# A change to a kernel

A Trainium2 kernel in raw Bass. Each change is traced through the code before it is run; then its result is given, and at the end why.

## The inputs

From the reference program:

~~~python
D_MODEL = 1024
BATCH = 1
SEQ = 512
DEPTH = 1
D_MIX = D_MODEL
D_REC = D_MIX // 2
D_ATT = D_MIX - D_REC
N_LRU_BLOCKS = 8
LRU_BLOCK = D_REC // N_LRU_BLOCKS
LRU_C = 8.0
CONV_WIDTH = 4
HEAD_DIM = 64
N_HEADS = D_ATT // HEAD_DIM
DILATED_PATTERNS = ((128, 1), (512, 4), (2048, 16))
ROPE_THETA = 10000.0
NORM_EPS = 1e-6
NEG_INF = -1e30
D_IN_PROJ = 2 * D_REC + 4 * D_ATT
SPLIT_IDX = (D_REC, 2 * D_REC, 2 * D_REC + D_ATT, 2 * D_REC + 2 * D_ATT, 2 * D_REC + 3 * D_ATT)
GRID_W = 64
CTX_LEN = 256
N_BRANCH = 3
BRANCH_WIDTH = D_MODEL // 2
POOL_WINDOWS = (2, 4, 8, 16)
POOL_GROUPS = len(POOL_WINDOWS)
POOL_GROUP_DIM = BRANCH_WIDTH // POOL_GROUPS
DIFF_HEAD_DIM = 64
DIFF_HEADS = BRANCH_WIDTH // (2 * DIFF_HEAD_DIM)
DIFF_V_DIM = 2 * DIFF_HEAD_DIM
DIFF_QK_WIDTH = DIFF_HEADS * 2 * DIFF_HEAD_DIM
DIFF_V_WIDTH = DIFF_HEADS * DIFF_V_DIM
ROPE_AXIS_FREQS = DIFF_HEAD_DIM // 4
Q_BLOCK = 128
RWKV_HEAD = 64
RWKV_HEADS = BRANCH_WIDTH // RWKV_HEAD
DECAY_LORA = 64
def setup_inputs(seed=0):
    out = dict(first_inputs(seed))
    for name, value in second_inputs(seed + 1).items():
        if name != "x":
            out[name + "_2"] = value
    return out
def setup_inputs(seed=0):
    import zlib
    import numpy as np
    out = dict(_drawn_inputs(seed))
    spreads = {}
    factors = {'conv_b': 3.531,
     'b_rg_a': 8.0,
     'b_rg_x': 8.0,
     'norm1_g_2': 4.24,
     'norm2_g_2': 3.234,
     'pool_scale_2': 3.405,
     'q_norm_g_2': 8.0,
     'k_norm_g_2': 8.0,
     'lambda_qk_2': 4.548,
     'subln_g_2': 27.596,
     'decay_w2_2': 6.55,
     'aaa_a0_2': 2.711,
     'aaa_a2_2': 3.628,
     'k_k_2': 22.417,
     'k_a_2': 3.399,
     'gn_w_2': 43.028,
     'gn_b_2': 64.0}
    for name, (base, spread) in spreads.items():
        noise = np.random.default_rng([zlib.crc32(name.encode()), seed]).standard_normal(out[name].shape)
        drawn = base * np.exp(spread * noise) if base else spread * noise
        out[name] = jnp.asarray(drawn.astype(out[name].dtype))
    for name, factor in factors.items():
        out[name] = (out[name] * factor).astype(out[name].dtype)
    return out
~~~

## The kernel

This version passes the check below. Parts that the changes do not touch are left out, as marked.

~~~python
import math
from contextlib import ExitStack
import numpy as np
import concourse.bass as bass
from concourse import mybir
F = mybir.dt.float32
I32 = mybir.dt.int32
U32 = mybir.dt.uint32
ALU = mybir.AluOpType
ACT = mybir.ActivationFunctionType
AX = mybir.AxisListType.X
D = 1024
S = 512
CTX = 256
NP = 16
NO = 8
# ... lines 17 to 21 left out
NCOL = 53100
# ... lines 23 to 62 left out
    def up(self, *name):
        self.n += 16
        self.at[name] = self.n
        return self.sem, 16
    def __getitem__(self, name):
        return self.sem, self.at.get(name if isinstance(name, tuple) else (name,), 0)
class Line:
# ... lines 70 to 74 left out
    def wait_ge(self, *tokens):
        for sem, value in tokens:
            if value > self.seen.get(id(sem), 0):
                self.seen[id(sem)] = value
                self.e.wait_ge(sem, value)
    def then_inc(self, *name):
        if not self.chain:
            self.ins.then_inc(self.sem, 1)
            self.n += 1
        assert self.dry or self.at[name] == self.n, name
        assert not self.dry or name not in self.at, name
        self.at[name] = self.n
        return self
    def mark(self, *name):
        self.at[name] = self.n
# ... lines 90 to 103 left out
    def dma(self, out, in_, signal, by_element=False):
        if by_element:
            self.e.dma_start(out, in_, allow_slow_non_contiguous=True).then_inc(*signal)
        else:
            self.e.dma_start(out, in_).then_inc(*signal)
    def gather(self, out, src, idx, signal):
        self.e.indirect_dma_start(out, None, src, bass.IndirectOffsetOnAxis(ap=idx, axis=0), bounds_check=S - 1, oob_is_err=False).then_inc(*signal)
# ... lines 111 to 113 left out
    def tt(self, out, a, b, op):
        self.begins()
        return self.ends(self.e.tensor_tensor(out, a, b, op))
    def ts(self, out, a, s1, s2, op0, op1=None):
        self.begins()
        if s2 is None:
            return self.ends(self.e.tensor_scalar(out, a, s1, None, op0))
        return self.ends(self.e.tensor_scalar(out, a, s1, s2, op0, op1))
# ... lines 122 to 130 left out
    def zero(self, out, value=0.0):
        self.begins()
        return self.ends(self.e.memset(out, value))
# ... lines 134 to 151 left out
    def act(self, out, a, func, **kw):
        self.begins()
        return self.ends(self.e.activation(out, a, func, **kw))
    def mm(self, out, lhs, rhs, start, stop):
        return self.ends(self.e.matmul(out, lhs, rhs, start=start, stop=stop))
    def tr(self, out, a, ident):
        return self.ends(self.e.transpose(out, a, ident))
# ... lines 159 to 194 left out
    def __init__(self, tile, n, top=0):
        self.t, self.n, self.top = tile, n, top
    def get(self, w, dt=None, **dims):
        a = self.t[:, self.top:self.top + w]
        self.top += w
        assert self.top <= self.n, (self.top, self.n)
        if dt is not None:
            a = a.bitcast(dt)
        if dims:
            names = " ".join(dims)
            a = a.rearrange(f"p ({names}) -> p {names}", **dims)
        return a
# ... lines 207 to 222 left out
class Stream:
    def __init__(self, bufs, counts, order):
        self.bufs, self.counts = bufs, counts
        self.slot = {c: n % len(bufs) for n, c in enumerate(order)}
        self.before = {c: order[n - len(bufs)] for n, c in enumerate(order) if n >= len(bufs)}
    def buf(self, c):
        return self.bufs[self.slot[c]]
    def count(self, c):
        return self.counts[self.slot[c]]
    def landed(self, c):
        return self.count(c)["w", c]
MAIN_CHUNKS = [0, 1, 2, 3, 6, 7, 8, 9, 10, 11, 4, 5, *range(14, 24), 12, 13, 24, 25, *range(26, 34), *range(40, 45)]
# ... lines 235 to 246 left out
def build(nc, T_):
# ... lines 248 to 255 left out
    fd = internal("fd", (S, D))
    out_rows = T_["out"].rearrange("o s d -> (o s) d")
    out_d = T_["out"].rearrange("o (t p) d -> p (o t) d", p=128)
    x_in = T_["x"].rearrange("o (t p) d -> p (o t) d", p=128)
    ctx_in = T_["ctx_2"].rearrange("o (t p) d -> p (o t) d", p=128)
    fdv = fd.rearrange("(t p) d -> p t d", p=128)
    ctx = ExitStack()
    with ctx:
        A_ = ctx.enter_context(nc.sbuf_tensor("arena", [128, NCOL], F))
        PSUM = ctx.enter_context(nc.psum_tensor("psum", [128, 8, 512], F))
        def sem(n):
            return ctx.enter_context(nc.semaphore(n))
        T, V, A, G, Y = Line(sem("s_pe"), False), Line(sem("s_dve"), True), Line(sem("s_act"), True), \
            Line(sem("s_pool"), True), Line(sem("s_sp"), False)
        ps = Psum(PSUM)
        counts = []
        def dma(name):
            counts.append(Count(sem("d_" + name)))
            return counts[-1]
        d_par, d_cst, d_x, d_bias, d_lnc, d_pos, d_wbd, d_na = [
            dma(n) for n in ("par", "cst", "x", "bias", "lnc", "pos", "wbd", "na")]
        d_mod = [dma(f"mod{i}") for i in range(3)]
        d_g1, d_n1, d_n3, d_tb, d_xd, d_br, d_rw, d_gn = [
            dma(n) for n in ("g1", "n1", "n3", "tb", "xd", "br", "rw", "gn")]
        d_xb, d_re0, d_re1, d_rt, d_fd, d_rc, d_out = [
            dma(n) for n in ("xb", "re0", "re1", "rt", "fd", "rc", "out")]
        d_wh = [[dma(f"wh{n}{i}") for i in range(2)] for n in range(2)]
        d_xg, d_yo = [dma("xg0"), dma("xg1")], [dma("yo0"), dma("yo1")]
        d_xgo, d_yoo = [dma("xgo0"), dma("xgo1")], [dma("yoo0"), dma("yoo1")]
        d_sp, d_kr, d_gw = [dma(f"sp{i}") for i in range(3)], [dma("kr0"), dma("kr1")], [dma(f"gw{i}") for i in range(3)]
        d_b4 = [dma("b40"), dma("b41")]
        d_gs, d_gl = dma("gs"), [dma(f"gl{i}") for i in range(8)]
        ar = Arena(A_, NCOL)
        wbufs = [ar.get(4096) for _ in range(3)]
        W = Stream(wbufs, [dma(f"w{i}") for i in range(3)], MAIN_CHUNKS)
        cst, par, eps = ar.get(NCONST), ar.get(NPARAM), ar.get(4)
        cs, lamc, iov, iovn = ar.get(256, k=8, v=32), ar.get(1), ar.get(16, I32), ar.get(1, I32)
        C = {n: cst[:, a:b] for n, (a, b) in CONSTS.items()}
        P = {n: par[:, a:b] for n, (a, b) in COLS.items()}
        ident, ones = C["ident"], C["ones"]
        mark0 = ar.top
        X, HT = ar.get(4096, t=4, d=1024), ar.get(4096, k=8, s=512)
        base = ar.top
        r0 = ar.get(4096)
        sg = r0[:, 0:24]
        bias = ar.get(14 * 128)
# ... lines 302 to 304 left out
        ht1 = [r0[:, 1024 * i:1024 * (i + 1)] for i in range(4)]
        XA, XC = ar.get(2064, m=4, s=516), ar.get(2048, m=4, s=512)
        dead = Arena(A_, 0, ar.top)
# ... lines 308 to 324 left out
        ar.top = base + 2048
        small = ar.get(64)
        mark2 = ar.top
# ... lines 328 to 342 left out
        ar.top = mark2
# ... lines 344 to 354 left out
        ar.top = mark4
# ... lines 356 to 364 left out
        class Rec:
            def __init__(self, d):
# ... lines 367 to 372 left out
                tt, ti, xb = g_(512, h=8, n=64), g_(512), g_(512)
# ... lines 374 to 392 left out
            def part(self, t, n, c):
                return (R[:, :, 128 * (c - 2):128 * (c - 1)], K[:, :, c4(c)], KK[:, :, c4(c)])[t] if n == 0 else self.own[t]
        c4 = lambda n: slice(128 * n, 128 * n + 128)
        recs = [Rec(d) for d in range(2)]
        GO, GP3 = ar.get(512), [ar.get(512, k=4, n=128) for _ in range(3)]
        b01_top = mark2 + 10240 + SMALL + 8192
        assert b01_top >= mark4
        ar.top = b01_top
        B01, MG = ar.get(4096, b=2, m=4, s=512), ar.get(4096, m=8, s=512)
        gt = [HT[:, i, :] for i in range(8)]
        early = W.buf(42)[:, 0:2048].rearrange("p (m s) -> p m s", m=4)
        br = [early, B01[:, 1], B2]
        ar.top = mark2 + 10240
# ... lines 406 to 413 left out
        grp, sm_, pg, dif, exd, g1_, g2_ = [ar.get(4) for _ in range(7)]
        gex = ar.get(16, t=4, e=4)
        OVi, OVx, cnt, ov, o1, onesr = [ar.get(32) for _ in range(6)]
        EID, EB = ar.get(16), ar.get(32)
        SUM = ar.get(160, t=5, e=32)
        TOK, IDX = ar.get(4, I32), ar.get(NB, I32)
        keep = ar.top
# ... lines 421 to 453 stand in the diff
        wk = lambda c: W.buf(c).rearrange("p (k n) -> p k n", k=8)
        wq = lambda c: W.buf(c).rearrange("p (k n) -> p k n", k=4)
        q4 = lambda b: b.rearrange("p (q s) -> p q s", q=4)
        def load(c):
            if c in W.before:
                Y.wait_ge(T["w", W.before[c]])
            Y.dma(W.buf(c), T_["w"][c], W.count(c).up("w", c))
# ... lines 461 to 464 left out
        def modulation_row(j):
            T.wait_ge(V["cs"], W.landed(j), *ps.take(ALL8, "mr", j))
            modulation_blocks(ps["mr", j], wk(j), range(8))
            T.then_inc("w", j)
        def modulation_columns(j):
            T.wait_ge(A["mr", j], d_cst["cst"], *ps.take(ALL8, "mc", j))
            T.tr(ps["mc", j][:, 0:128], mrow[j % 3], ident)
            T.then_inc("mc", j)
        def turn8(name, n, h, ring):
            for half in range(2):
                T.wait_ge(*ps.take(ring, name, n, half))
# ... lines 476 to 478 left out
                T.then_inc(name, n, half)
        def turn8_act(name, n, dst, i):
            A.wait_ge(T[name, n, 0])
            A.act(dst[:, 0:4, c4(i)], q4(ps[name, n, 0]), ACT.Copy).then_inc(name, n, 0)
            ps.free(A.last(), name, n, 0)
        def turn8_dve(name, n, dst, i):
            V.wait_ge(T[name, n, 1])
            V.cp(dst[:, 4:8, c4(i)], q4(ps[name, n, 1])).then_inc(name, n, 1)
# ... lines 487 to 507 left out
        def pre_scalar():
            def row(j):
# ... lines 510 to 512 left out
                A.act(mrow[j % 3], ps["mr", j][:, 0:128], ACT.Copy).then_inc("mr", j)
# ... lines 514 to 522 left out
            A.act(small1[:, 12:16], small1[:, 0:4], ACT.Sqrt, bias=eps[:, 0:1], scale=1.0 / D).then_inc("sq1")
# ... lines 524 to 533 left out
        def pre_vector():
# ... lines 535 to 541 left out
            V.zero(eps[:, 2:3], value=0.0).then_inc("eps")
# ... lines 543 to 549 left out
            for i in range(4):
                V.ts(ht1[i], X[:, i, :], small1[:, 24 + i:25 + i], None, ALU.mult).then_inc("n1", i)
# ... lines 552 to 571 left out
        def proj1_tensor():
# ... lines 573 to 578 left out
            for t, (c, m) in enumerate(PROJ1):
                T.wait_ge(W.landed(c), *ps.take(ALL8, "p1", c, m))
# ... lines 581 to 592 left out
        def proj1_scalar():
# ... lines 594 to 598 left out
            for t, (c, m) in enumerate(PROJ1):
# ... lines 600 to 602 left out
                if c == 6:
                    A.act(XA[:, m, 4:516], b, ACT.Copy).then_inc("xa", m)
# ... lines 605 to 607 left out
                elif c == 10:
                    A.wait_ge(V["yan"])
                    A.act(VN[:, m, :], b, ACT.Copy).then_inc("v1", m)
# ... lines 611 to 663 left out
        def ada_tensor(j, q, ring):
            c = ada_chunk(j)
            if q == 0:
                T.wait_ge(W.landed(c), *ps.take(ring, "ada", j))
# ... lines 668 to 670 left out
        def ada_vector(j):
            V.wait_ge(T["w", ada_chunk(j)], d_bias["bias"])
# ... lines 673 to 676 left out
            V.tt(mrow[j % 3], ps["ada", j][:, 0:128], bias[:, c4(j - 4)], ALU.add).then_inc("ada", j)
# ... lines 678 to 707 left out
        def lru_scalar(t):
            m = t - 1
            if 0 <= m < 4:
# ... lines 711 to 717 left out
                A.act(s_, r_, ACT.Tanh, scale=lw[6][:, m:m + 1]).then_inc("th", m)
# ... lines 719 to 723 left out
            if t == 8:
                A.wait_ge(V["ya", 3])
                for m in range(4):
                    A.act(squares[m], XC[:, m, :], ACT.Square).then_inc("rsq", m)
            if t == 10:
                A.wait_ge(T["rs"])
                A.act(norm, ps["rs"], ACT.Sqrt, bias=eps[:, 0:1], scale=1.0 / 512).then_inc("rsr")
# ... lines 731 to 813 left out
        def att_scalar():
            for x in range(len(IT1) + 3):
# ... lines 816 to 824 left out
                if 0 <= x - 2 < len(IT1):
# ... lines 826 to 829 left out
                    A.act(PTb[(x - 2) % 2][:, 0:n], ps["pt1", x - 2][:, 0:n], ACT.Copy).then_inc("pt1", x - 2)
                    ps.free(A.last(), "pt1", x - 2)
                if 0 <= x - 3 < len(IT1) and IT1[x - 3][1] == 7:
# ... lines 833 to 835 left out
                    A.act(st1[:, 44 + i:45 + i], st1[:, 40 + i:41 + i], ACT.Sqrt, bias=eps[:, 0:1],
                          scale=1.0 / 512).then_inc("yr", i)
        def att_gated_vector(i):
            V.wait_ge(T["yt", i])
            V.cp(YBT[:, :, c4(i)], q4(ps["yt", i])).then_inc("ybt", i)
# ... lines 841 to 875 left out
        def out1_sync():
# ... lines 877 to 879 left out
            Y.wait_ge(T["pv1", 31], V["yb", 3], V["yan"], A["yr", 3], *mods_stored(9))
# ... lines 881 to 894 left out
        def out1_tensor():
            T.wait_ge(V["yan"])
            for i in range(4):
                if i == 1:
                    att_gated_tensor(3)
                for hf in range(2):
                    T.wait_ge(W.landed(12 + hf), V["ybt", i], *ps.take(ALL8, "mix", i, hf))
# ... lines 902 to 913 left out
            T.wait_ge(W.landed(26), A["f2", 2, 0], V["f2", 2, 1], *ps.take(ALL8, "p2", "pool", 0))
# ... lines 915 to 921 left out
        def out1_scalar():
            def rms(x, n):
                A.act(sq2, x, ACT.Square, accum_out=nst[:, n:n + 1])
                A.act(nst[:, 16 + n:17 + n], nst[:, n:n + 1], ACT.Sqrt, bias=eps[:, 0:1], scale=1.0 / D).then_inc("nst", n)
            A.wait_ge(T["pv1", 31], V["yb", 3])
            for i in range(4):
# ... lines 928 to 932 left out
                A.act(msb[i % 2][:, 0:512], ps["mix", i, 0], ACT.Copy).then_inc("mix", i)
# ... lines 934 to 943 left out
        def out1_vector():
# ... lines 945 to 954 left out
            for i in range(4):
# ... lines 956 to 966 left out
                V.tt(X[:, i, :], X[:, i, :], mx, ALU.add).then_inc("x1", i)
# ... lines 968 to 999 left out
        def proj2_tensor():
# ... lines 1001 to 1015 left out
            for n, m in TILES2:
                c = CHUNK2[n]
                if (n, m) != ("pool", 0):
                    T.wait_ge(W.landed(c), *ps.take(ALL8, "p2", n, m))
# ... lines 1020 to 1033 left out
        def proj2_scalar():
            def normed(n, m):
# ... lines 1036 to 1041 left out
                A.act(sq_of[n](m), ps["p2", n, m][:, 0:w], ACT.Square).then_inc("sq", n, m)
                yield
                A.wait_ge(T["bs", n, m])
                A.act(sq_of[n](m), ps["bs", n, m][:, 0:w], ACT.Sqrt, bias=eps[:, 0:1], scale=1.0 / 64).then_inc("rt", n, m)
# ... lines 1046 to 1048 left out
            for n, m in TILES2:
                if n == "pool":
                    A.wait_ge(T["p2", n, m], V["pz"])
                    A.act(PP[:, m, 8:520], ps["p2", n, m], ACT.Copy).then_inc("pool", m)
# ... lines 1053 to 1057 left out
                elif n == "v":
                    A.wait_ge(T["p2", n, m])
                    A.act(VD[:, m, :], ps["p2", n, m], ACT.Copy).then_inc("v2", m)
# ... lines 1061 to 1066 left out
        def proj2_vector():
            def pooled(m):
# ... lines 1069 to 1072 left out
                src, step, n, j = u, 1, 528, 0
                while step < w:
# ... lines 1075 to 1077 left out
                    src, n, step, j = dst, n2_, step * 2, j + 1
# ... lines 1079 to 1086 left out
            def normed(n, m):
                w, raw, sq = wide(n), raw_of[n](m), sq_of[n](m)
                yield
                V.wait_ge(A["rt", n, m])
# ... lines 1091 to 1104 left out
            V.zero(PP).then_inc("pz")
# ... lines 1106 to 1128 left out
        def diff_tensor():
# ... lines 1130 to 1134 left out
            def entry(fi, ks):
                if ks[0] == 0:
                    T.wait_ge(W.landed(30), *ps.take(FBANK, "p3", fi))
# ... lines 1138 to 1170 left out
        def diff_scalar():
            A.wait_ge(T["end2"], V["end2"], d_br["b0"])
            for x in range(NX + 4):
# ... lines 1174 to 1185 left out
                if 0 <= x - 2 < NX:
# ... lines 1187 to 1189 left out
                    A.act(AT[(x - 2) % 2], ps["pt2", x - 2][:, 0:768], ACT.Copy).then_inc("pt2", x - 2)
# ... lines 1191 to 1204 left out
                if 0 <= x - 4 < NX and IT2[x - 4][1] == 3:
# ... lines 1206 to 1209 left out
                    A.act(st2[:, 36:40], st2[:, 52:56], ACT.Sqrt, scale=1.0 / 128).then_inc("yd", i)
            A.mark("end3")
        def diff_vector():
            def out(i):
                V.wait_ge(T["tb", i])
                V.cp(B1[:, :, c4(i)], q4(ps["tb", i])).then_inc("b1", i)
                ps.free(V.last(), "tb", i)
            for x in range(NX + 5):
# ... lines 1218 to 1224 left out
                if 0 <= x - 1 < NX:
                    o, p = 4 * ((x - 1) % 2), Pm[(x - 1) % 3]
                    rc = st2[:, 16 + o:17 + o]
# ... lines 1228 to 1230 left out
                    V.stt(p[0], p[1], rc, p[0], ALU.mult, ALU.subtract).then_inc("mix2", x - 1)
# ... lines 1232 to 1253 left out
        def gate_load(i):
            n, m, h_ = i // 16, i // 2 % 8, i % 2
            if i > 2:
                Y.wait_ge(T["gw", i - 3])
            src = T_["w"][34 + 2 * n + m // 4, :, 1024 * (m % 4) + 512 * h_:1024 * (m % 4) + 512 * h_ + 512]
            Y.dma(GP3[i % 3].rearrange("p k n -> p (k n)"), src, d_gw[i % 3].up(i))
        def proj3_sync():
            for c in (30, 31, 32, 33):
                load(c)
            Y.wait_ge(*end3())
# ... lines 1264 to 1269 left out
        def proj3_tensor():
# ... lines 1271 to 1285 left out
            for c, m, fi in TILES3:
                T.wait_ge(W.landed(c))
# ... lines 1288 to 1307 left out
        def proj3_scalar():
# ... lines 1309 to 1317 left out
            def keys(m):
                A.wait_ge(V["kk0", m])
                A.act(kt[m % 2], KK[:, m, :], ACT.Square).then_inc("kq", m)
# ... lines 1321 to 1328 left out
            for c, m, fi in TILES3:
# ... lines 1330 to 1337 left out
                A.act(PR[fi % 2][:, 258:770], ps["p3", fi], ACT.Copy).then_inc("p3", fi)
# ... lines 1339 to 1441 left out
        def gate_scalar(j):
# ... lines 1443 to 1446 left out
            A.act(GO, ps["gt", n, m], ACT.Copy).then_inc("gt", n, m)
            ps.free(A.last(), "gt", n, m)
        half = lambda a, lv: a.rearrange("p h (b two m) -> p h b two m", two=2, m=1 << lv)
# ... lines 1450 to 1457 left out
        def rec_sync():
            for j in range(24):
# ... lines 1460 to 1462 left out
                Y.wait_ge(A["gt", *GJ[j]])
# ... lines 1464 to 1480 left out
        def finish_scalar(c, st, wait):
            yield
            A.wait_ge(V["fv", c])
            A.act(st[:, 16:24], st[:, 8:16], ACT.Sqrt, bias=eps[:, 1:2], scale=1.0 / 64).then_inc("fr", c)
# ... lines 1485 to 1487 left out
            A.act(B2[:, :, c4(c - 2)], q4(ps["ft", c]), ACT.Copy).then_inc("b2", c)
# ... lines 1489 to 1518 left out
        def rec_tensor(step, d, n, h_, fin):
# ... lines 1520 to 1567 left out
            elif step[0] == "u":
                lv = int(step[1])
                T.wait_ge(V["xb", d, n, lv], *ps.take(ring, "lu", d, n, lv))
# ... lines 1571 to 1643 left out
        def rec_scalar(step, d, n, h_, fin):
# ... lines 1645 to 1656 left out
            elif step == "p2":
# ... lines 1658 to 1668 left out
                A.act(B.DD[n % 3].rearrange("p m c -> p (m c)").unsqueeze(2), B.Lr[:, :, 64 * (1 - d):64 * (1 - d) + 1],
                      ACT.Copy).then_inc("e", d, n)
            elif step == "kn":
                for j in range(2):
# ... lines 1673 to 1677 left out
                    A.act(B.KNB[n % 2][:, j, :], ps["kn", d, n, j], ACT.Copy).then_inc("kn", d, n, j)
# ... lines 1679 to 1692 left out
            elif step == "y":
                if lat(d, n) and not second(n):
                    A.wait_ge(T["y", d, n])
                    A.act(YS[:, c - 2, :], ps["y", d, n], ACT.Copy).then_inc("y", c)
# ... lines 1697 to 1703 left out
        def rec_gpsimd():
            G.wait_ge(*end4())
            for d in range(2):
# ... lines 1707 to 1709 left out
                G.zero(recs[d].MP[0]).then_inc("z", d)
            for d in range(2):
                G.zero(recs[d].GB[1])
                G.zero(recs[d].GK[1]).then_inc("z1", d)
# ... lines 1714 to 1716 left out
            for n in range(1, 6):
                for d in range(2):
# ... lines 1719 to 1721 left out
                    for t in range(3):
                        if t or lat(d, n):
                            src, o = kd[t].rearrange("p (m s) -> p m s", m=4), 128 * c - (256 if t == 0 else 0)
# ... lines 1725 to 1730 left out
        def rec_vector(step, d, n, h_, fin):
# ... lines 1732 to 1790 left out
            elif step[0] == "x":
# ... lines 1792 to 1800 left out
                V.then_inc("xb", d, n, lv)
# ... lines 1802 to 1818 left out
            elif step == "a":
                if (n, h_) == (0, 0):
                    V.wait_ge(G["z", d])
                    V.zero(B.MP[0]).then_inc("mp", d, 0)
# ... lines 1823 to 1844 left out
        def merge_sync():
            def gate(j):
                Y.dma(gt[j % 8], gd[j], d_gl[j % 8].up(j))
            Y.wait_ge(*rend(0), d_gs["gs", 23])
            for j in range(8):
                gate(j)
            Y.wait_ge(*rend(1))
            Y.dma(B01[:, 1].rearrange("p m s -> p (m s)"), brd[1], d_re1.up("b1"))
            for j in range(8, 24):
                Y.wait_ge(V["mg", *GJ[j - 8]])
                gate(j)
                if j == 9:
                    Y.wait_ge(T["br", 0, 7])
# ... lines 1858 to 1862 left out
        def merge_gpsimd():
            G.wait_ge(T["lu", 0, 5, 5], V["tu", 0, 5])
            G.dma(early.rearrange("p m s -> p (m s)"), brd[0], d_re0.up("b0"))
            for c in (40, 41):
                if c == 41:
                    G.wait_ge(*rend(0), *rend(1))
                G.wait_ge(T["w", W.before[c]])
# ... lines 1870 to 1877 left out
        def merge_tensor(last):
            for n, m in GJ:
                cb = 40 + n
                T.wait_ge(d_b4[n]["w"] if n < 2 else W.landed(cb), *ps.take(BRBANK, "br", n, m))
                if m == 0:
                    T.wait_ge(*([d_re0["b0"]], [d_re1["b1"]], [A["b2", c] for c in (2, 3, 4, 5)])[n])
# ... lines 1884 to 1901 left out
        def merge_vector(last):
            V.wait_ge(*rend(0), *rend(1))
            for j, (n, m) in enumerate(GJ):
                if (n, m) == (2, 0):
# ... lines 1906 to 1911 left out
                    V.wait_ge(d_rt["tok"])
# ... lines 1913 to 1916 left out
                    V.tt(WG, WRT, bc(GC, 36), ALU.mult).then_inc("wg")
# ... lines 1918 to 1933 left out
        def route_tensor():
# ... lines 1935 to 1939 left out
            def out(i, hf, part):
                if part == 0:
                    T.wait_ge(W.landed(43 + hf), *ps.take(SIX, "ow", i, hf))
# ... lines 1943 to 1948 left out
            def turned(i, half):
                T.wait_ge(V["x2", i, half], *ps.take(SIX, "f4", i, half))
                for q in range(4):
                    T.tr(ps["f4", i, half][:, c4(q)], X[:, i, c4(4 * half + q)], ident)
                T.then_inc("f4", i, half)
            def logits(i, half):
                if half == 0:
                    T.wait_ge(*ps.take(SIX, "rt", i))
                T.wait_ge(A["f4", i, half])
                for k in range(4 * half, 4 * half + 4):
                    T.mm(ps["rt", i][:, 0:36], HT[:, k, c4(i)], WG[:, k, :], k == 0, k == 7)
                if half:
                    T.then_inc("rt", i)
# ... lines 1962 to 1994 left out
            T.mark("end5")
        def over_slots_tensor(p):
            if p in (0, 14):
                n, w, part = (("gate", NP, in_pair), ("gate2", NO, in_over))[p == 14]
                T.wait_ge(V[n], *ps.take(ALL8, n))
                for i in range(4):
                    for j in range(2):
                        T.mm(ps[n][:, 0:w], at_row(i, j), part(i, j), (i, j) == (0, 0), (i, j) == (3, 1))
# ... lines 2003 to 2007 left out
                        T.wait_ge(V["slot2", i, j])
                        T.mm(ps["slots2"][:, 0:NO], at_row(i, j), in_over(i, j), (i, j) == (0, 0), (i, j) == (3, 1))
                T.then_inc("slots2")
        def route_scalar():
            ss = small
            def turned(i, half):
                A.wait_ge(T["f4", i, half])
# ... lines 2015 to 2022 stand in the diff
                for j in range(2):
                    A.act(at_row(i, j), C["iota128"], ACT.Identity, scale=Q12[:, i, j:j + 1], bias=P12[:, i, j:j + 1])
                A.then_inc("ar", i)
            A.wait_ge(T["br36"])
            A.act(BR, ps["br36"][:, 0:36], ACT.Copy).then_inc("br36")
            ps.free(A.last(), "br36")
            for i in range(4):
                square(i, 0)
                if i:
                    rows(i - 1)
                turned(i, 0)
                square(i, 1)
                A.then_inc("sq", i)
                turned(i, 1)
# ... lines 2037 to 2043 stand in the diff
            A.wait_ge(V["dif"])
            A.act(exd, dif, ACT.Exp).then_inc("exd")
            A.mark("end5")
# ... lines 2047 to 2058 stand in the diff
            ss = small
            def out(i, hf):
                xs = X[:, i, hf * 512:(hf + 1) * 512]
                V.wait_ge(T["ow", i, hf])
                V.tt(tt_[hf], ps["ow", i, hf], rowA[:, hf * 512:(hf + 1) * 512], ALU.mult)
                ps.free(V.last(), "ow", i, hf)
                V.wait_ge(d_xb["x"])
                V.tt(xs, xs, tt_[hf], ALU.add).then_inc("x2", i, hf)
            def norm(i):
                V.wait_ge(A["sq", i])
                V.stt(ss[:, 8 + i:9 + i], ss[:, i:i + 1], EPS, ss[:, 4 + i:5 + i], ALU.add, ALU.add).then_inc("sm", i)
                V.wait_ge(A["ss", i])
                V.rec(ss[:, 16 + i:17 + i], ss[:, 12 + i:13 + i]).then_inc("rs", i)
            def group(i):
                V.wait_ge(T["rt", i], A["br36"])
                V.stt(GP[:, i, 0:4], ps["rt", i][:, 0:4], ss[:, 16 + i:17 + i], BR[:, 0:4], ALU.mult, ALU.add)
                V.stt(LG, ps["rt", i][:, 4:36], ss[:, 16 + i:17 + i], BR[:, 4:36], ALU.mult, ALU.add)
                ps.free(V.last(), "rt", i)
# ... lines 2077 to 2118 left out
            V.ts(IDX[:, 0:NP], ps["slots"][:, 0:NP], float(NOBODY), None, ALU.add).then_inc("idx")
# ... lines 2120 to 2141 left out
        def over_slots_vector():
# ... lines 2143 to 2180 left out
            for i in range(4):
                for j in range(2):
                    V.ts(at_row(i, j), C["iota128"], PT[:, i, j:j + 1], None, ALU.is_equal)
                    V.ts(in_over(i, j), C["iota32"][:, NP:NB], DF[:, i, j:j + 1], TOKF[:, i:i + 1], ALU.is_equal, ALU.mult)
# ... lines 2185 to 2189 left out
            V.ts(IDX[:, NP:NB], ps["slots2"][:, 0:NO], float(NOBODY), None, ALU.add)
# ... lines 2191 to 2194 left out
            ps.free(V.last(), "slots2")
            for i in range(4):
                for j in range(2):
                    V.ts(in_over(i, j), C["iota32"][:, NP:NB], DF[:, i, j:j + 1], Gg[:, i, j:j + 1], ALU.is_equal, ALU.mult)
            V.mark("gate2")
            yield
            yield
            V.wait_ge(T["gate2"])
            V.cp(WTS[:, NP:NB], ps["gate2"][:, 0:NO])
# ... lines 2204 to 2210 stand in the diff
                        G.wait_ge(T["tn", p - 2, 1])
                    G.gather(XG[p % 2], fd, IDX[:, p:p + 1], d_xg[p % 2].up("xg", p))
                if p > 2:
                    G.wait_ge(V["yo", p - 3])
                    G.wait_ge(d_out["x", 3] if p == 3 else d_yo[p % 2]["yo", p - 4])
                    G.scatter_add(out_rows, IDX[:, p - 3:p - 2], YO[(p - 3) % 2], d_yo[(p - 3) % 2].up("yo", p - 3))
        def piece(p, q):
# ... lines 2218 to 2234 stand in the diff
        def expert_turn_tensor(T, ps, p, xg):
            T.wait_ge(xg)
            for half_ in range(2):
                T.wait_ge(*ps.take(ALL8, "tn", p, half_))
                for q in range(4):
                    T.tr(ps["tn", p, half_][:, c4(q)], XG[p % 2][:, c4(4 * half_ + q)], ident)
                T.then_inc("tn", p, half_)
        def expert_enter_tensor(T, V, A, ps, p, j, W_):
            w = [W_.buf((p, 2 * j + s)).rearrange("p (k n) -> p k n", k=8) for s in range(2)]
            T.wait_ge(W_.landed((p, 2 * j)), W_.landed((p, 2 * j + 1)), A["xt", p], V["xt", p], *ps.take(ALL8, "en", p, j))
# ... lines 2245 to 2270 stand in the diff
        def experts_tensor(T, V, A, ps, W_, xg, n, over_slots=lambda p: None):
            expert_turn_tensor(T, ps, 0, xg[0]["xg", 0])
            for p in range(n + 1):
                if p < n:
                    expert_enter_tensor(T, V, A, ps, p, 0, W_)
                if p >= 1:
                    expert_back_tensor(T, V, ps, p - 1)
                if p < n:
                    expert_enter_tensor(T, V, A, ps, p, 1, W_)
                if p + 1 < n:
                    expert_turn_tensor(T, ps, p + 1, xg[(p + 1) % 2]["xg", p + 1])
                over_slots(p)
                if p >= 1:
                    expert_leave_tensor(T, A, ps, p - 1, W_)
# ... lines 2285 to 2294 stand in the diff
            for p in range(n + 1):
                if p < n:
                    V.wait_ge(A["sg", p])
# ... lines 2298 to 2306 stand in the diff
                if p:
                    if p > 2:
                        V.wait_ge(yo[(p - 1) % 2]["yo", p - 3])
                    if n == NP and p == 1:
                        V.wait_ge(T["gate"])
                        V.cp(WTS[:, 0:NP], ps["gate"][:, 0:NP])
                        ps.free(V.last(), "gate")
                    V.wait_ge(d_rc["rowC"])
                    for hf in range(2):
                        V.wait_ge(T["dn", p - 1, hf])
                        cols = slice(512 * hf, 512 * hf + 512)
                        V.stt(YO[(p - 1) % 2][:, cols], ps["dn", p - 1, hf], WTS[:, first + p - 1:first + p], rowC[:, cols], ALU.mult, ALU.mult)
                        ps.free(V.last(), "dn", p - 1, hf)
                    V.mark("yo", p - 1)
                    next(over_slots, None)
# ... lines 2322 to 2331 stand in the diff
            for p in range(n + 1):
# ... lines 2333 to 2345 stand in the diff
        end6 = lambda: (T["end6"], V["end6"], A["end6"], G["end6"], d_yo[0]["yo", NP - 2], d_yo[1]["yo", NP - 1])
        oT, oV, oA, oG = Line(sem("o_pe"), False), Line(sem("o_dve"), True), Line(sem("o_act"), True), Line(sem("o_pool"), True)
        ops = Psum(PSUM)
        def over_load(r, p, q):
            if (p, q) in WO.before:
                Y.wait_ge(oT["we", WO.before[p, q]])
            src = T_["w"][0] if Y.dry else T_["w"][bass.ds(r * 3 + (45 + q // 2), 1)][0]
            Y.dma(WO.buf((p, q)), src, WO.count((p, q)).up("w", (p, q)))
        def over_sync(e):
            Y.wait_ge(*end6())
            for p in range(NO + 1):
                r = [None if Y.dry else e.value_load(iov[0:1, j:j + 1], min_val=0, max_val=31) for j in (p, p + NO) if p < NO]
# ... lines 2358 to 2363 left out
            Y.wait_ge(d_yoo[0]["yo", NO - 2], d_yoo[1]["yo", NO - 1])
        def over_gpsimd(e):
            G.wait_ge(*end6())
            for p in range(NO + 3):
                if p < NO:
                    if p > 1:
                        G.wait_ge(oT["tn", p - 2, 1])
# ... lines 2371 to 2390 left out
        def tail_sync():
            Y.wait_ge(*end6())
# ... lines 2393 to 2494 left out
        def sync_program(e):
# ... lines 2496 to 2507 left out
            else:
                seen = dict(Y.seen)
                Y.wait_ge(V["iov"])
# ... lines 2511 to 2604 left out
def mask_constants():
# ... lines 2606 to 2610 left out
    for d in range(2):
# ... lines 2612 to 2618 left out
        before = (t < s) if d == 0 else (t > s)
# ... lines 2620 to 2672 left out
~~~

## The check

Each version is built for the chip and then run in the instruction-level simulator with its race detector on. The run must end, and the outputs must be finite and agree with the reference within bounds. A version can fail by a data race, a semaphore race, a deadlock, NaN or inf, wrong values, a read of memory that it has not written, or a refusal by the build. The simulator fills memory that was never written with NaN and refuses most reads of bytes that still belong to an earlier tile.

## Change 1, to the kernel above

~~~diff
--- before.py
+++ after.py
@@ -421,33 +421,33 @@
         assert keep == mark2 + 10240 + SMALL, keep - mark2 - 10240
         ROWS = r0[:, 1024:2048]
         mod2 = Arena(A_, base + 1024, base)
-        WG, GC, SHC, BR, LG = mod2.get(288, k=8, e=36), mod2.get(8), mod2.get(8), mod2.get(36), mod2.get(32)
-        ar.top = mark2 + 2048
-        ht3 = [ar.get(1024) for _ in range(4)]
+        WG, BR, LG = mod2.get(288, k=8, e=36), mod2.get(36), mod2.get(32)
+        EB10 = A_[:, mark2:mark2 + 4096]
+        ar.top = mark2 + 4096
+        ht3 = [ar.get(1024) for _ in range(2)]
         tt_ = [ar.get(512) for _ in range(2)]
         ar.top = mark2 + 8192
         YO = [ar.get(1024) for _ in range(2)]
         rowA = YO[0]
-        SHB = ht3[3].rearrange("p (k n) -> p k n", k=8)
+        SHB = ht3[1].rearrange("p (k n) -> p k n", k=8)
         ar.top = keep
         rest = [ar.get(4096) for _ in range(2)]
         assert ar.top == b01_top
         ar.top += 4096
         rest += [ar.get(4096), HT.rearrange("p k s -> p (k s)")]
-        WRT = ar.get(288, k=8, e=36)
-        ar.top = mark2
-        XG = [ar.get(1024) for _ in range(2)]
-        XT = [ar.get(1024, k=8, s=128) for _ in range(2)]
-        SGm, AC = [ar.get(512) for _ in range(2)], [ar.get(512) for _ in range(2)]
-        ACT_T = [ar.get(512, k=4, s=128) for _ in range(2)]
+        tail = ar.get(528)
+        WRT, ACT_T = tail[:, 0:288].rearrange("p (k e) -> p k e", k=8), tail[:, 0:512].rearrange("p (k s) -> p k s", k=4)
+        GC, SHC = tail[:, 512:520], tail[:, 520:528]
+        XG, SGm = ht3, tt_
+        XT = r0[:, 0:1024].rearrange("p (k s) -> p k s", k=8)
+        ar.top = mark2 + 7168
         rowC = ar.get(1024)
-        assert ar.top <= mark2 + 8192
         j0 = len(MAIN_CHUNKS) % 3
-        ebufs = [*rest[0:2], wbufs[j0], B01.rearrange("p b m s -> p (b m s)"), wbufs[(j0 + 1) % 3], wbufs[(j0 + 2) % 3],
+        ebufs = [*rest[0:2], wbufs[j0], B01.rearrange("p b m s -> p (b m s)"), EB10, wbufs[(j0 + 1) % 3], wbufs[(j0 + 2) % 3],
                  rest[2], rest[3], X.rearrange("p t d -> p (t d)")]
         def used(n):
             return [c for p in range(n + 1) for c in [(p, q) for q in range(4 if p < n else 0)] + [(p - 1, q) for q in (4, 5) if p]]
-        WE = Stream(ebufs, [dma(f"we{i}") for i in range(9)], used(NP))
+        WE = Stream(ebufs, [dma(f"we{i}") for i in range(10)], used(NP))
         WO = Stream(ebufs[0:6], [dma(f"wo{i}") for i in range(6)], used(NO))
         hl = lambda k: HT[:, k, :]
         hc = lambda k: HCT[:, k, :]
@@ -2015,8 +2015,10 @@
                 A.act(HT[:, 4 * half:4 * half + 4, c4(i)], q4(ps["f4", i, half]), ACT.Copy).then_inc("f4", i, half)
                 ps.free(A.last(), "f4", i, half)
             def square(i, hf):
+                if i > 1:
+                    A.wait_ge(d_fd[i - 2])
                 A.wait_ge(V["x2", i, hf])
-                A.act(ht3[i][:, 512 * hf:512 * hf + 512], X[:, i, 512 * hf:512 * hf + 512], ACT.Square, scale=1.0 / 32,
+                A.act(ht3[i % 2][:, 512 * hf:512 * hf + 512], X[:, i, 512 * hf:512 * hf + 512], ACT.Square, scale=1.0 / 32,
                       accum_out=ss[:, 4 * hf + i:4 * hf + i + 1])
             def rows(i):
                 A.wait_ge(V["sb", i])
@@ -2037,7 +2039,7 @@
                 A.wait_ge(V["sm", i])
                 A.act(ss[:, 12 + i:13 + i], ss[:, 8 + i:9 + i], ACT.Sqrt).then_inc("ss", i)
                 A.wait_ge(V["rs", i])
-                A.act(ht3[i], X[:, i, :], ACT.Copy, scale=ss[:, 16 + i:17 + i]).then_inc("h3", i)
+                A.act(ht3[i % 2], X[:, i, :], ACT.Copy, scale=ss[:, 16 + i:17 + i]).then_inc("h3", i)
             rows(3)
             A.wait_ge(V["gex"])
             A.act(gex, gex, ACT.Exp).then_inc("gex")
@@ -2047,12 +2049,9 @@
         def route_gpsimd():
             G.wait_ge(T["ow", 0, 0], V["mg", 2, 7])
             G.dma(rowC, mods2[0, 5120:6144].partition_broadcast(128), d_rc.up("rowC"))
-            for b in XG:
-                G.zero(b)
-            G.mark("xg")
             for i in range(4):
                 G.wait_ge(A["h3", i])
-                G.dma(fdv[:, i, :], ht3[i], d_fd.up(i))
+                G.dma(fdv[:, i, :], ht3[i % 2], d_fd.up(i))
                 G.wait_ge(V["x2", i, 1])
                 G.dma(out_d[:, i, :], X[:, i, :], d_out.up("x", i))
         def route_vector():
@@ -2204,7 +2203,7 @@
             ps.free(V.last(), "gate2")
         end5 = lambda: (T["end5"], V["end5"], A["end5"], d_fd[3])
         def experts_gpsimd():
-            G.wait_ge(V["idx"], d_fd[3], G["xg"])
+            G.wait_ge(V["idx"], d_fd[3])
             for p in range(NP + 3):
                 if p < NP:
                     if p > 1:
@@ -2218,17 +2217,29 @@
             return 45 + 3 * (p + NP * (q % 2)) + q // 2
         def experts_sync():
             ended = (T["br0"], V["br0"], A["br0"], d_rt["tok"])
-            free = [ended, ended, (T["w", MAIN_CHUNKS[-3]],), (T["w", 41],), (T["w", MAIN_CHUNKS[-2]],), (T["w", MAIN_CHUNKS[-1]],),
+            free = [ended, ended, (T["w", MAIN_CHUNKS[-3]],), (T["w", 41],), (T["w", 42],), (T["w", MAIN_CHUNKS[-2]],), (T["w", MAIN_CHUNKS[-1]],),
                     (T["ow", 3, 1],), (T["rt", 3],), (T["f4", 3, 1], A["h3", 3], d_out["x", 3], d_xg[0]["xg", 0])]
             half_of = lambda a, hf: a.rearrange("p (k n) -> p k n", k=4)[:, :, 512 * hf:512 * hf + 512]
             def halves(p):
                 for hf in range(2):
+                    if hf and p == NP - 1:
+                        for part in range(2):
+                            for q in (4, 5):
+                                b, src = [half_of(a, hf)[:, 2 * part:2 * part + 2] for a in (WE.buf((p, q)), T_["w"][piece(p, q)])]
+                                Y.dma(b, src, WE.count((p, q)).up("w", (p, q)) if part else d_wh[p % 2][q - 4].up("part"))
+                        continue
                     for q in (4, 5):
                         b, src = WE.buf((p, q)), T_["w"][piece(p, q)]
                         Y.dma(half_of(b, hf), half_of(src, hf), WE.count((p, q)).up("w", (p, q)) if hf else d_wh[p % 2][q - 4].up("half"))
             for n, (p, q) in enumerate(used(NP)):
-                Y.wait_ge(*(free[n] if n < 9 else (T["we", WE.before[p, q]],)))
-                if p < NP - 2 or q < 4:
+                if WE.before.get((p, q)) == (0, 0):
+                    Y.wait_ge(T["enh"])
+                    for c in used(NP)[n:n + 2]:
+                        Y.dma(WE.buf(c)[:, 0:2048], T_["w"][piece(*c)][:, 0:2048], WE.count(c).up("w0", c))
+                Y.wait_ge(*(free[n] if n < 10 else (T["we", WE.before[p, q]],)))
+                if WE.before.get((p, q)) in ((0, 0), (0, 1)):
+                    Y.dma(WE.buf((p, q))[:, 2048:4096], T_["w"][piece(p, q)][:, 2048:4096], WE.count((p, q)).up("w", (p, q)))
+                elif p < NP - 2 or q < 4:
                     Y.dma(WE.buf((p, q)), T_["w"][piece(p, q)], WE.count((p, q)).up("w", (p, q)))
                 elif q == 5:
                     halves(p)
@@ -2245,26 +2256,31 @@
             for k in range(8):
                 for s in range(2):
                     r = slice(64 * s, 64 * s + 64)
-                    T.mm(ps["en", p, j][r, :], XT[p % 2][:, k, r], w[s][:, k, :], k == 0, k == 7)
+                    T.mm(ps["en", p, j][r, :], XT[:, k, r], w[s][:, k, :], k == 0, k == 7)
+                if W_ is WE and (p, j, k) == (0, 0, 3):
+                    T.then_inc("enh")
             T.then_inc("en", p, j)
             for q in (2 * j, 2 * j + 1):
                 T.mark("we", (p, q))
         def expert_back_tensor(T, V, ps, p):
             T.wait_ge(V["ac", p], *ps.take(ALL8, "eb", p))
             for q in range(4):
-                T.tr(ps["eb", p][:, c4(q)], AC[p % 2][:, c4(q)], ident)
+                T.tr(ps["eb", p][:, c4(q)], SGm[p % 2][:, c4(q)], ident)
             T.then_inc("eb", p)
         def expert_leave_tensor(T, A, ps, p, W_):
             w = [W_.buf((p, 4 + s)).rearrange("p (k n) -> p k n", k=4) for s in range(2)]
             parted = W_ is WE and p >= NP - 2
             T.wait_ge(A["act", p])
             for hf in range(2):
-                T.wait_ge(*[d_wh[p % 2][q - 4]["half"] if parted and hf == 0 else W_.landed((p, q)) for q in (4, 5)])
+                last = parted and p == NP - 1 and hf == 1
+                T.wait_ge(*[d_wh[p % 2][q - 4]["part" if last else "half"] if last or parted and hf == 0 else W_.landed((p, q)) for q in (4, 5)])
                 T.wait_ge(*ps.take(ALL8, "dn", p, hf))
                 for k in range(4):
+                    if last and k == 2:
+                        T.wait_ge(*[W_.landed((p, q)) for q in (4, 5)])
                     for s in range(2):
                         r = slice(64 * s, 64 * s + 64)
-                        T.mm(ps["dn", p, hf][r, :], ACT_T[p % 2][:, k, r], w[s][:, k, hf * 512:(hf + 1) * 512], k == 0, k == 3)
+                        T.mm(ps["dn", p, hf][r, :], ACT_T[:, k, r], w[s][:, k, hf * 512:(hf + 1) * 512], k == 0, k == 3)
                 T.then_inc("dn", p, hf)
             for q in (4, 5):
                 T.mark("we", (p, q))
@@ -2285,10 +2301,10 @@
         def experts_vector(T, V, A, ps, n, first, yo, over_slots=iter(())):
             def turn(p):
                 V.wait_ge(T["tn", p, 1])
-                if p > 1:
-                    V.wait_ge(T["en", p - 2, 1])
+                if p > 0:
+                    V.wait_ge(T["en", p - 1, 1])
                 for k in range(4, 8):
-                    V.ts(XT[p % 2][:, k, :], ps["tn", p, 1][:, c4(k - 4)], GC[:, k:k + 1], SHC[:, k:k + 1], ALU.mult, ALU.add)
+                    V.ts(XT[:, k, :], ps["tn", p, 1][:, c4(k - 4)], GC[:, k:k + 1], SHC[:, k:k + 1], ALU.mult, ALU.add)
                 V.then_inc("xt", p)
                 ps.free(V.last(), "tn", p, 1)
             turn(0)
@@ -2298,9 +2314,7 @@
                     V.tt(SGm[p % 2], SGm[p % 2], ps["en", p, 0], ALU.mult)
                     ps.free(V.last(), "en", p, 0)
                     V.wait_ge(T["en", p, 1])
-                    if p > 1:
-                        V.wait_ge(T["eb", p - 2])
-                    V.tt(AC[p % 2], SGm[p % 2], ps["en", p, 1], ALU.mult).then_inc("ac", p)
+                    V.tt(SGm[p % 2], SGm[p % 2], ps["en", p, 1], ALU.mult).then_inc("ac", p)
                     ps.free(V.last(), "en", p, 1)
                 if p + 1 < n:
                     turn(p + 1)
@@ -2322,10 +2336,10 @@
         def experts_scalar(T, V, A, ps, n):
             def turn(p):
                 A.wait_ge(T["tn", p, 0])
-                if p > 1:
-                    A.wait_ge(T["en", p - 2, 1])
+                if p > 0:
+                    A.wait_ge(T["en", p - 1, 1])
                 for k in range(4):
-                    A.act(XT[p % 2][:, k, :], ps["tn", p, 0][:, c4(k)], ACT.Identity, scale=GC[:, k:k + 1], bias=SHC[:, k:k + 1])
+                    A.act(XT[:, k, :], ps["tn", p, 0][:, c4(k)], ACT.Identity, scale=GC[:, k:k + 1], bias=SHC[:, k:k + 1])
                 A.then_inc("xt", p)
                 ps.free(A.last(), "tn", p, 0)
             turn(0)
@@ -2333,13 +2347,13 @@
                 if p < n:
                     A.wait_ge(T["en", p, 0])
                     if p > 1:
-                        A.wait_ge(V["ac", p - 2])
+                        A.wait_ge(T["eb", p - 2])
                     A.act(SGm[p % 2], ps["en", p, 0], ACT.Sigmoid).then_inc("sg", p)
                 if p >= 1:
                     A.wait_ge(T["eb", p - 1])
-                    if p > 2:
-                        A.wait_ge(T["dn", p - 3, 1])
-                    A.act(ACT_T[(p - 1) % 2], q4(ps["eb", p - 1]), ACT.Copy).then_inc("act", p - 1)
+                    if p > 1:
+                        A.wait_ge(T["dn", p - 2, 1])
+                    A.act(ACT_T, q4(ps["eb", p - 1]), ACT.Copy).then_inc("act", p - 1)
                     ps.free(A.last(), "eb", p - 1)
                 if p + 1 < n:
                     turn(p + 1)
~~~

### Trace

1. The hunks in diff order.
- Layout: `GC`/`SHC` leave `mod2` for `tail[:, 512:528]`. `ht3` goes from four tiles to two at mark2+4096. `EB10` is mark2..mark2+4096. `XG` becomes `ht3`, `SGm` becomes `tt_`, `XT` becomes `r0[:, 0:1024]` (single), and `ACT_T` becomes `tail[:, 0:512]` (single). `AC` goes. `WE` gets 10 buffers and semaphores.
- `route_scalar`: `square` waits `d_fd[i - 2]` for i > 1; squares and `h3` go to `ht3[i % 2]`.
- `route_gpsimd`: the zeroing of `XG` and its mark go; the store reads `ht3[i % 2]`.
- `experts_gpsimd`: the `G["xg"]` wait goes.
- `experts_sync`: a tenth `free` entry `T["w", 42]`; the last pair's second half is split in `part` 0 and 1; early half loads `w0` go after `enh`.
- Tensor: single `XT`, `enh`, transposes from `SGm`, a `part` wait, single `ACT_T`.
- Vector and scalar: waits tightened for single `XT` and `ACT_T`; the product is in place in `SGm`.

2. Addresses. `ht3` is mark2+4096..6144, `tt_` 6144..7168, `rowC` 7168..8192, `YO` 8192..10240. The old list was 2048+2048+1024+1024+1024 = 7168 words before `rowC`, so `rowC` stays put. `SHB = ht3[1]` is mark2+5120..6144, exactly the old `ht3[3]`. It is now overwritten at i = 1 rather than 3, but A passes `A.wait_ge(T["br36"])` before any square, so the matmul that uses `SHB` is past. `tail` grows by 240 words over `WRT`; the total depends on unprinted sizes, so no sum is formed, and `get` asserts the limit.

3. Does `XT` in r0[0:1024] hit `WG` (288), `BR` (36), `LG` (32), all at base..base+356? The first write is in `turn(0)`, after `T["tn", 0, ..]`, which follows gather 0, which follows `V["idx"]`. The logits matmuls and group steps feed idx, so they are done. `ACT_T` over `WRT`: `V.tt(WG, WRT, ...)` is far earlier. `GC` and `SHC` lie past column 512, clear of `ACT_T`. These likely close; some of the steps that feed idx, and where `in_pair` lives, are left out.

4. `EB10` is filled after `T["w", 42]`, the end of the last branch. Sync has earlier waited `rend(0)` and `rend(1)` in `merge_sync`, so recurrence buffers there are finished. Whether merge temporaries sit there is in left-out lines.

5. Order of `used(16)`: n=0..3 are (0,0..3), n=4..9 are (1,0..3),(0,4),(0,5), n=10 is (2,0) with before (0,0), n=11 is (2,1) with before (0,1). At n=10 the first 2048 columns (k 0..3) of both load after `enh`, which is attached to the matmul s=1 at k=3. The second halves wait `we`. The two increments on each count are waited only by `landed`, the later total. No intermediate wait, so this closes.

6. Single `XT`, trip p: T runs en(p,0), back(p-1), en(p,1), turn(p+1). V and A write XT for p+1 after `T["en", p, 1]`. `ACT_T` for p-1 waits `T["dn", p - 2, 1]`, issued in trip p-1. Sigmoid p=2 into `SGm[0]` waits `T["eb", 0]`, from trip 1. No cycle: every awaited step is earlier in T's order.

7. Unwritten bytes in `XG` without the zeroing? Both `ht3` tiles were filled with finite normed rows, so rows that a gather skips hold finite values. Gather 0 waits `d_fd[3]`, value 64, the total of four stores, so all reads of `ht3` are complete.

8. Now `A.wait_ge(d_fd[i - 2])`. `d_fd` is one count: one semaphore, with `up(i)` giving 16, 32, 48, 64. At i=2 A waits for 16. Can another store's increments meet that wait? A's order: h3 of 1 is incremented at the end of trip 1, before `square(2, 0)`. G then passes `A["h3", 1]` and issues store 1 on the same semaphore. Between store 0 and store 1 G waits only `V["x2", 0, 1]` and `A["h3", 1]`, neither of which implies that store 0 completed. So stores 0 and 1 may both be in flight while A waits for 16.

9. The Trainium skill's DMA page says a DMA's 16 increments come from engines finishing independently, and that with two DMAs in flight on one semaphore a wait for the first multiple can be passed early by the second's increments; it asks for one semaphore per in-flight slot. Nor does one queue order completions. So 16 can be reached by a mix of stores 0 and 1, after which A overwrites `ht3[0]` while store 0 may still read it. The same holds at i=3: a wait for 32 with store 2 in flight. The old code waited only for `d_fd[3]`, the total, so the intermediate wait is new.

10. The `part` loads, p = 15: `halves` issues `d_wh[1][q - 4].up("half")` (16) for q 4 and 5, then at once `.up("part")` (32) on the same two semaphores, with no wait between. T waits `["half"]` = 16 before hf=0. Part 0's increments can meet that wait while the half is not all landed. Pair 14 uses `d_wh[0]`, so there it is clean. This is a second instance of the same fault.

11. Contrast with `d_xg[0]["xg", 0]` in the last `free` entry: the next increment there is gather 2, behind `T["tn", 0, 1]`, which itself waited for gather 0. Only full 16s are possible, so that one is sound. Steps 8 and 10 lack such a chain.

12. Ranking. The first met is the wait on `d_fd[0]` at i=2, ambiguous on the structure of the program, not on a value of data. The `half`/`part` wait follows near the end. The overwriting of `ht3[0]` against store 0 is the consequent data race, but the unordered increments come first. No deadlock or missing write was found. Forecast: a semaphore race is reported at the `d_fd` wait.

Verdict before the run: it fails with a semaphore race (chance of passing: 10 in 100).

### Result

The version failed with a semaphore race.

~~~text
SemaphoreRace: Activation (I-15933) waits for semaphore $128 d_fd >= 16, which can be met by Pool (I-16551) (incremented it to 16) and also by Pool (I-16555) (incremented it to 32): on hardware the wait may pass after either.
~~~

## Trying a fix

Steps 8 and 9 found this: Activation waits for `d_fd` >= 16, store 0, while Pool's store 1 (I-16555, to 32) may already be counting. Pool must hold each store until the previous one has landed. Step 10's `half`/`part` wait has the same slip and needs separate semaphores.

~~~diff
--- before.py
+++ after.py
@@ -280,5 +280,5 @@
         d_xb, d_re0, d_re1, d_rt, d_fd, d_rc, d_out = [
             dma(n) for n in ("xb", "re0", "re1", "rt", "fd", "rc", "out")]
-        d_wh = [[dma(f"wh{n}{i}") for i in range(2)] for n in range(2)]
+        d_wh = [[dma(f"wh{n}{i}") for i in range(2)] for n in range(3)]
         d_xg, d_yo = [dma("xg0"), dma("xg1")], [dma("yo0"), dma("yo1")]
         d_xgo, d_yoo = [dma("xgo0"), dma("xgo1")], [dma("yoo0"), dma("yoo1")]
@@ -2052,4 +2052,6 @@
             for i in range(4):
                 G.wait_ge(A["h3", i])
+                if i:
+                    G.wait_ge(d_fd[i - 1])
                 G.dma(fdv[:, i, :], ht3[i % 2], d_fd.up(i))
                 G.wait_ge(V["x2", i, 1])
@@ -2227,5 +2229,5 @@
                             for q in (4, 5):
                                 b, src = [half_of(a, hf)[:, 2 * part:2 * part + 2] for a in (WE.buf((p, q)), T_["w"][piece(p, q)])]
-                                Y.dma(b, src, WE.count((p, q)).up("w", (p, q)) if part else d_wh[p % 2][q - 4].up("part"))
+                                Y.dma(b, src, WE.count((p, q)).up("w", (p, q)) if part else d_wh[2][q - 4].up("part"))
                         continue
                     for q in (4, 5):
@@ -2274,5 +2276,5 @@
             for hf in range(2):
                 last = parted and p == NP - 1 and hf == 1
-                T.wait_ge(*[d_wh[p % 2][q - 4]["part" if last else "half"] if last or parted and hf == 0 else W_.landed((p, q)) for q in (4, 5)])
+                T.wait_ge(*[d_wh[2 if last else p % 2][q - 4]["part" if last else "half"] if last or parted and hf == 0 else W_.landed((p, q)) for q in (4, 5)])
                 T.wait_ge(*ps.take(ALL8, "dn", p, hf))
                 for k in range(4):
~~~

Store i now starts only after store i - 1 has landed, so its increments follow every increment that Activation's wait counts. The `part` loads get two semaphores of their own, each carrying one DMA. The new Pool wait depends only on a DMA already issued, so it closes no cycle. Two more semaphores should fit. The main risk is a hidden overlap of `EB10` or `tail` with a buffer in left-out lines. Chance of passing: 77 in 100.

The patched version passed the check.

The run confirms that no race is reported with both edits in; neither hunk was run alone, and the patched version was not run on a chip. The patch cures both waits but adds more order than needed. "Pool must hold each store" is too strong: one `d_fd` semaphore per `ht3` tile would also do, if the waits on `d_fd[3]` then named the totals of both. "Needs separate semaphores" is too strong as well: Sync could wait for `half` before it issues `part`. It gives up the overlap of successive `fdv` stores, and Pool stands still meanwhile. The `part` hunk keeps its overlap.

## Why change 1 failed

The rule comes from the message and from the DMA page of the Trainium skill: one semaphore per in-flight slot, or an order that keeps the next DMA's increments behind those that a wait counts. Before the change each of the four stores read an `ht3` tile of its own, and the printed waits on `d_fd` were for its total.

A chip could be harmed too: by that page, store 1's early engine increments can fill the count, and the square then overwrites `ht3[0]` while store 0 reads it. The harm itself was not run.

The trace in hindsight. The forecast was right. Step 8 decided it, and step 9 supplied the rule. The result settles step 8's wait for 16; step 9's wait for 32 at i=3 was not reported. Step 10's second fault, `half` (16) and `part` (32) on `d_wh[1]`, was not reported either; the patched version lacks it, since `part` moves to `d_wh[2]`. Step 11's sound case, `d_xg[0]["xg", 0]`, stands in the patched version. Step 2's claim about the `SHB` matmul rests on left-out lines, and step 4 leaves the merge temporaries open for the same reason.

To carry over. When a change adds a wait for an intermediate value of a DMA semaphore, check that no later DMA on that semaphore can be issued before the earlier one is known complete or the wait has passed; otherwise give each in-flight buffer its own semaphore, or order the later DMA behind the earlier one's completion.
